# Hybrid model: latent attention, gated convolution, second attention, linear recurrence, feed-forwards

A Trainium2 kernel in Tile, and a series of changes to it. Each change is traced through the code, then its result is given.

`PLAN` lists the 128 x 128 weight blocks of `wall` in the order in which PE takes them; `Stream` loads sixteen blocks per `raw` tile on the SP queue and splits each half of eight blocks into `hi` and `lo`, so that `product` issues three matmuls per block, while blocks named in `NATIVE` are multiplied directly from `raw`. `linear` and its relatives call `w.ahead` to split coming halves, and `linear` then runs queued convolution taps from `bg` after its products. All PSUM tiles share tag `ps` with eight one-bank slots, `split` keeps at most six halves ahead, and `raw` has three slots. PE and SP run in code order; elsewhere, apart from the first `tc.manual_schedule()` block and the issue-order tokens `tables` and `conv`, the scheduler orders instructions by the reads and writes of each tile. At the end `down1` is computed partly by `fast_pair`, which shares four products among the output quarters, and `rest`, `finish` and `store` combine and normalise them.

## The inputs

The reference program's inputs, by name, type and shape:

~~~text
x: float32 [1, 256, 1024]
positions: int32 [1, 256]
norm1_g: float32 [1, 1024]
w_in: float32 [1, 1024, 3744]
conv_dw_w: float32 [1, 31, 512]
conv_dw_b: float32 [1, 512]
conv_ln_g: float32 [1, 512]
conv_ln_b: float32 [1, 512]
w_conv_out: float32 [1, 512, 1024]
b_conv_out: float32 [1, 1024]
q_norm_g: float32 [1, 384]
w_uq: float32 [1, 384, 768]
kv_norm_g: float32 [1, 256]
w_ukv: float32 [1, 256, 1024]
w_mla_out: float32 [1, 512, 1024]
w_out: float32 [1, 1024, 1024]
norm2_g: float32 [1, 1024]
w_ffn_up: float32 [1, 1024, 5632]
ffn_dw_w: float32 [1, 3, 5632]
ffn_dw_b: float32 [1, 5632]
w_ffn_down: float32 [1, 2816, 1024]
norm_f_g: float32 [1024]
meta_tokens_2: float32 [16, 1024]
norm_mix_2: float32 [2, 1024]
norm_mlp_2: float32 [2, 1024]
sb_w_qkv_2: float32 [1, 1024, 3072]
sb_w_o_2: float32 [1, 1024, 1024]
lru_w_in_2: float32 [1, 1024, 2048]
lru_conv_w_2: float32 [1, 4, 1024]
lru_conv_b_2: float32 [1, 1024]
lru_w_rg_2: float32 [1, 8, 128, 128]
lru_b_rg_2: float32 [1, 1024]
lru_w_ig_2: float32 [1, 8, 128, 128]
lru_b_ig_2: float32 [1, 1024]
lru_lambda_2: float32 [1, 1024]
lru_w_out_2: float32 [1, 1024, 1024]
mlp_w_up_2: float32 [2, 1024, 4096]
mlp_w_down_2: float32 [2, 4096, 1024]
norm_final_2: float32 [1024]
~~~

## The kernel

This version passes the check below. Parts that the changes do not touch are left out, as marked.

~~~python
from collections import deque
from contextlib import ExitStack
import numpy as np
import concourse.bass as bass
import concourse.tile as tile
from concourse import mybir
F32 = mybir.dt.float32
F32R = mybir.dt.float32r
I32 = mybir.dt.int32
AF = mybir.ActivationFunctionType
ALU = mybir.AluOpType
AX = mybir.AxisListType
EVERYWHERE = {AF.Identity, AF.Copy, AF.Square, AF.Abs, AF.Relu}
PSUM = bass.MemoryType.PSUM
P = 128
D = 1024
S = 256
NM = 16
T = S + NM
KD = D // P
EPS = 1e-6
UB = 16
HB = 8
N_RAW = 3
N_SPLIT = 6
LOOK = 4
GELU_AT = 4
Y_AT = {4: (0,), 5: (1, 2), 6: (3, 4, 5), 7: (6, 7)}
REC_GATES = {5: (0, 1, 2), 6: (3, 4), 7: (5, 6)}
NATIVE = {"w_uq", "w_ukv"}
DMA_GATES = (0, 3, 5, 7, 9, 11, 13, 15)
NB = (3, 3, 2, 1, 5, 14)
WARM = 12
SCAN_N = 2
SCAN_AT = {2: (0, 1), 3: (2, 3), 4: (4, 5), 5: (6, 7)}
TAIL = 6
AHEAD = 1
ABREAST = 3
UP_ABREAST = 1
REC_ABREAST = 2
HEADS = 8
FF = 2816
NFF = FF // P
SB_HEADS = 16
NH2 = 4096 // P
MLA_SCALE = 96.0 ** -0.5
NEG = -1e30
VEC = {}
_off = 0
for _n, _c in (("norm1_g", 8), ("conv_dw_w", 4 * 31), ("conv_dw_b", 4), ("conv_ln_g", 4),
# ... lines 51 to 57 left out
NVEC = _off
CST = {}
# ... lines 60 to 64 left out
NCST = _off
def constants():
    c = np.zeros((P, NCST), np.float32)
    def put(name, a):
        o, n = CST[name]
        c[:, o:o + n] = a
# ... lines 71 to 95 left out
def cut(*sizes):
    edges = np.cumsum((0,) + sizes)
    assert edges[-1] == 8
    return [list(range(a, b)) for a, b in zip(edges, edges[1:])]
GROUPS = {
# ... lines 101 to 104 left out
def weight_plan():
    plan = []
    def cols(name, c0, nk):
        for k in range(nk):
            plan.append((name, k, c0))
    def cols_abreast(name, c0s, nk):
        for k in range(nk):
            for c0 in c0s:
                plan.append((name, k, c0))
    def groups(name, nk):
        for ms in GROUPS[name]:
            for k in range(nk):
                for m in ms:
                    plan.append((name, k, m * P))
# ... lines 119 to 131 left out
    for m in range(16):
        cols("w_g", (14 + m) * P, 8)
    groups("w_mla", 4)
    groups("w_co", 4)
    groups("w_out", 8)
    cols_abreast("w_up", [(i % 2 * NFF + i // 2) * P for i in range(2 * UP_ABREAST)], 8)
    for j in range(UP_ABREAST, NFF):
        cols("w_up", j * P, 8)
        cols("w_up", FF + j * P, 8)
    groups("w_down", NFF)
    cols_abreast("sb_qkv", [s * D for s in range(3)], 8)
    for p in range(1, 8):
        for s in range(3):
            cols("sb_qkv", s * D + p * P, 8)
    groups("sb_o", 8)
    cols_abreast("up0", [m * P for m in range(ABREAST)], 8)
    for m in range(ABREAST, NH2):
        cols("up0", m * P, 8)
    groups("down0", NH2)
    cols_abreast("lru_in", [D + m * P for m in range(REC_ABREAST)], 8)
    for m in range(REC_ABREAST, 8):
        cols("lru_in", D + m * P, 8)
    for m in range(8):
        cols("lru_in", m * P, 8)
    groups("lru_out", 8)
    cols_abreast("up1", [m * P for m in range(ABREAST)], 8)
    for m in range(ABREAST, NH2):
        cols("up1", m * P, 8)
    for k in range(NH2):
        for m in range(8):
            plan.append(("down1", k, m * P))
    return plan
PLAN = weight_plan()
NBLK = len(PLAN)
NU = (NBLK + UB - 1) // UB
FAST = (2, 3, 5, 7, 8, 10, 12)
DOWN1 = next(i for i, e in enumerate(PLAN) if e[0] == "down1") // HB
def items():
    out = []
    for h in range(NBLK // HB):
        j, odd = divmod(h - DOWN1, 2)
        if h < DOWN1 or j not in FAST:
            out.append(("half", h))
        elif odd:
            out.extend((("m21", h), ("s12", h), ("s34", h)))
        else:
            out.append(("top", h))
    return out
ITEMS = items()
GATE0 = next(i for i, e in enumerate(PLAN) if e[0] == "w_g") // HB
BY_DMA = {GATE0 + m for m in DMA_GATES}
class Stream:
    def __init__(self, nc, w_ap, raw_pool, split_pool):
        self.nc, self.w = nc, w_ap
        self.raw_pool, self.split_pool = raw_pool, split_pool
        self.raw, self.half, self.done = {}, {}, {}
        self.n_dma = self.n_half = self.pos = 0
        self.nhalf = (NBLK + HB - 1) // HB
    def dma(self):
        u = self.n_dma
        if u >= NU:
            return
        t = self.raw_pool.tile([P, UB * P], F32, tag="raw", name=f"raw{u}")
        n = min(UB, NBLK - u * UB) * P
        step = n // 2 if u == 1 else n
        for o in range(0, n, step):
            self.nc.sync.dma_start(out=t[:, o:o + step], in_=self.w[u][:, o:o + step])
        self.raw[u] = t
        self.done[u] = 0
        self.n_dma += 1
    def dma_first(self):
        t = self.raw[0] = self.raw_pool.tile([P, UB * P], F32, tag="raw", name="raw0")
        self.done[0] = 0
        self.n_dma = 1
        for o in range(0, UB * P, 512):
            self.nc.sync.dma_start(out=t[:, o:o + 512], in_=self.w[0][:, o:o + 512])
            yield
    def parts(self, h, src, n, step):
        hi, lo = self.half[h]
        for q in range(0, n, step):
            r = slice(q, q + step)
            self.nc.scalar.copy(out=hi[:, r], in_=src[:, r])
            self.nc.vector.tensor_tensor(out=lo[:, r], in0=src[:, r], in1=hi[:, r].bitcast(F32),
                                         op=ALU.subtract)
    def first_part(self, raw, i):
        hi, lo = self.half[i // 2]
        r = slice(i % 2 * 512, i % 2 * 512 + 512)
        src = raw[:, i * 512:(i + 1) * 512]
        self.nc.scalar.copy(out=hi[:, r], in_=src)
        self.nc.vector.tensor_tensor(out=lo[:, r], in0=src, in1=hi[:, r].bitcast(F32), op=ALU.subtract)
    def native(self, h):
        return PLAN[h * HB][0] in NATIVE
    def source(self, h):
        per = UB // HB
        u = h // per
        while self.n_dma <= u:
            self.dma()
        o = (h % per) * HB * P
        return self.raw[u][:, o:o + HB * P]
    def sums(self, h):
        (m11, m12), (m21, m22) = ((x[:, 0:512], x[:, 512:1024]) for x in (self.source(h - 1), self.source(h)))
        t = self.sum_tile()
        for i, (x, y) in enumerate(((m21, m22), (m12, m22), (t[:, 0:512], m12), (t[:, 1024:1536], m11))):
            self.nc.vector.tensor_tensor(out=t[:, i * 512:(i + 1) * 512], in0=x, in1=y, op=ALU.add)
        return t
    def split(self):
        i = self.n_half
        if i >= len(ITEMS) or i - N_SPLIT >= self.pos // HB:
            return False
        kind, h = ITEMS[i]
        per = UB // HB
        u = h // per
        src = self.source(h)
        n = HB * P
        if self.native(h):
            self.half[i] = (src, None)
        else:
            hi = self.split_pool.tile([P, HB * P], F32R, tag="wh", name=f"wh{i}")
            lo = self.split_pool.tile([P, HB * P], F32R, tag="wl", name=f"wl{i}")
            self.half[i] = (hi, lo)
            if kind == "m21":
                self.sum = self.sums(h)
                n = 512
            elif kind == "s12":
                src = self.sum[:, 0:1024]
            elif kind == "s34":
                src = self.sum[:, 1024:2048]
            if h in BY_DMA:
                self.nc.scalar.copy(out=hi, in_=src)
                self.nc.scalar.mul(out=lo, in_=src, mul=-1.0)
                a, o = divmod(h * HB, UB)
                self.nc.gpsimd.dma_start(out=lo, in_=self.w[a][:, o * P:(o + HB) * P], accum_op=ALU.add)
            elif i > 1:
                self.parts(i, src, n, 512 if i < 4 else n)
            if kind in ("half", "s12"):
                self.done[u] += 1
            if kind == "s34":
                self.done[(h - 1) // per] += 1
        self.n_half += 1
        self.refill()
        return True
    def refill(self):
        per = UB // HB
        while self.raw:
            u = min(self.raw)
            if self.done[u] < min(per, self.nhalf - u * per):
                break
            del self.raw[u]
            self.dma()
    def ahead(self, look=LOOK):
        self.refill()
        while self.n_half < self.pos // HB + look:
            if not self.split():
                break
    def take(self, key, n=1):
        b = self.pos
        h, o = divmod(b, HB)
        assert o + n <= HB
        for i in range(ITEMS[h][1] * HB + o, ITEMS[h][1] * HB + o + n):
            assert PLAN[i] == key if n == 1 else PLAN[i][0] == key, (PLAN[i], key)
        while self.n_half <= h:
            assert self.split()
        hi, lo = self.half[h]
        self.pos += n
        if self.pos % HB == 0:
            del self.half[h]
            if lo is None:
                self.done[ITEMS[h][1] // (UB // HB)] += 1
        r = slice(o * P, (o + n) * P)
        return hi[:, r], None if lo is None else lo[:, r]
def build(tc, wall, x_t, meta_t, pos, vec, cst, gw, g_fin, out):
    nc = tc.nc
    ctx = ExitStack()
    with ctx:
        ctx.enter_context(tc.manual_schedule(engines={mybir.EngineType.PE, mybir.EngineType.SP}))
        enter = ctx.enter_context
        raw_pool = enter(tc.tile_pool(name="raw", bufs=N_RAW))
        split_pool = enter(tc.tile_pool(name="split", bufs=N_SPLIT))
        one = enter(tc.tile_pool(name="one", bufs=1))
        row = enter(tc.tile_pool(name="row", bufs=1))
        tmp = enter(tc.tile_pool(name="tmp", bufs=2))
        ps = enter(tc.tile_pool(name="ps", bufs=1, space=PSUM))
        bg = deque()
        def psum(tag, bufs):
            return ps.tile([P, 512], F32, tag="ps", bufs=8, name="ps_" + tag)
        def mm_tile():
            return psum("mm", 3)
        def t272(tag, bufs=2, dt=F32):
            return tmp.tile([P, T], dt, tag=tag, bufs=bufs, name=tag)
        vec_t = one.tile([P, NVEC], F32, name="vec_t")
        cst_t = one.tile([P, NCST], F32, name="cst_t")
        xres = one.tile([P, KD, T], F32, name="xres")
        w = Stream(nc, wall, raw_pool, split_pool)
        def v(name, i=0, n=1):
            o, _ = VEC[name]
            return vec_t[:, o + i:o + i + n]
        def c(name):
            o, n = CST[name]
            return cst_t[:, o:o + n]
        ident = c("ident")
        ones = one.tile([P, P], F32, name="ones")
        ident_r = one.tile([P, P], F32R, name="ident_r")
        nones_r = one.tile([P, P], F32R, name="nones_r")
        ntri_r = one.tile([P, P], F32R, name="ntri_r")
        mask_r = one.tile([P, 288], F32R, name="mask_r")
        def tables(name):
            i = nc.scalar.preload_act_table_set(name)
            tc.stamp_issue_order_token(i.ins, "tables")
        def act(out, in_, func, **kw):
            i = nc.scalar.activation(out=out, in_=in_, func=func, **kw)
            if func not in EVERYWHERE:
                tc.stamp_issue_order_token(i.ins, "tables")
            return i
        def operand(tag, n=KD):
            h = one.tile([P, n, T], F32R, tag=tag + "h", name=tag + "h")
            l = one.tile([P, n, T], F32R, tag=tag + "l", name=tag + "l")
            return h, l
        def split(src, hi, lo):
            nc.scalar.copy(out=hi, in_=src)
            nc.vector.tensor_tensor(out=lo, in0=src, in1=hi.bitcast(F32), op=ALU.subtract)
        def split_v(src, hi, lo):
            nc.vector.tensor_copy(hi, src)
            nc.vector.tensor_tensor(out=lo, in0=src, in1=hi.bitcast(F32), op=ALU.subtract)
        def split_g(src, g, hi, lo):
            act(out=hi, in_=src, func=AF.Identity, scale=g)
            nc.vector.scalar_tensor_tensor(out=lo, in0=src, scalar=g, in1=hi.bitcast(F32),
                                           op0=ALU.mult, op1=ALU.subtract)
        def split_c(src, k, hi, lo):
            act(out=hi, in_=src, func=AF.Identity, scale=k)
            nc.vector.scalar_tensor_tensor(out=lo, in0=src, scalar=k, in1=hi.bitcast(F32),
                                           op0=ALU.mult, op1=ALU.subtract)
        def tt(out_, a, b, op=ALU.mult):
            return nc.vector.tensor_tensor(out=out_, in0=a, in1=b, op=op)
        def stt(out_, a, s, b, op0, op1):
            return nc.vector.scalar_tensor_tensor(out=out_, in0=a, scalar=s, in1=b, op0=op0, op1=op1)
        def mm(out_, lhsT, rhs, start, stop):
            nc.tensor.matmul(out=out_, lhsT=lhsT, rhs=rhs, start=start, stop=stop,
                             skip_group_check=True)
        def product(out_, key, x, start, stop):
            wh, wl = w.take(key)
            if wl is None:
                mm(out_, wh, x, start, stop)
                return
            xh, xl = x
            mm(out_, wh, xh, start, False)
            mm(out_, wl, xh, False, False)
            mm(out_, wh, xl, False, stop)
        def linear(name, col, xs, nk, out_, n_bg=0, look=LOOK):
            w.ahead(look)
            for k in range(nk):
                product(out_, (name, k, col), xs(k), k == 0, k == nk - 1)
            w.ahead(look)
            for _ in range(min(n_bg, len(bg))):
                bg.popleft()()
        def linears(name, cols, xs, nk, outs, look=LOOK):
            w.ahead(look)
            for k in range(nk):
                for col, out_ in zip(cols, outs):
                    product(out_, (name, k, col), xs(k), k == 0, k == nk - 1)
                w.ahead(look)
        def linear_groups(name, xs, nk, n, each, between=None):
            for ms in GROUPS[name]:
# ... lines 394 to 403 left out
                for m in ms:
                    each(m, outs[m][:, :n])
        def sq_acc(acc, src, first, scale=1.0):
            n = src.shape[-1]
            if first:
                act(out=acc, in_=src, func=AF.Square, scale=scale)
                return
            s = t272("sq")
            act(out=s[:, :n], in_=src, func=AF.Square, scale=scale)
            tt(acc, acc, s[:, :n], ALU.add)
        def rsqrt_row(total, dst, n_feat, bias=None):
            bias = eps_t if bias is None else bias
            r = t272("rt", 1)
            n = dst.shape[-1]
            act(out=r[:, :n], in_=total, func=AF.Ln, scale=1.0 / n_feat, bias=bias)
            act(out=dst, in_=r[:, :n], func=AF.Exp, scale=-0.5)
            q = t272("sq")
            act(out=r[:, :n], in_=total, func=AF.Identity, scale=1.0 / n_feat, bias=bias)
            i = act(out=q[:, :n], in_=dst, func=AF.Square)
            tc.stamp_issue_order_token(i.ins, "tables")
            stt(q[:, :n], q[:, :n], -0.5, r[:, :n], ALU.mult, ALU.mult)
            stt(dst, q[:, :n], 1.5, dst, ALU.add, ALU.mult)
        def rms_row(acc, dst, n_feat):
            n = dst.shape[-1]
            t = psum("tr", 2)
            mm(t[:, :n], ones, acc, True, True)
            rsqrt_row(t[:, :n], dst, n_feat)
        eps_t = one.tile([P, 1], F32, name="eps_t")
        eps2_t = one.tile([P, 1], F32, name="eps2_t")
        eps_ones = one.tile([P, P], F32, name="eps_ones")
        pos_i = one.tile([P, S], I32, name="pos_i")
        R = NM
        rstd = t272("rstd", 1)
        ah, al = operand("A")
        with tc.manual_schedule(), tc.tile_pool(name="pro", bufs=1) as pro:
# ... lines 439 to 455 left out
            sq = [pro.tile([P, 2, S], F32, tag="sq%d" % k, name="sq%d" % k) for k in range(4)]
            def x_split(k):
                split_g(xres[:, k, R:], v("norm1_g", k), ah[:, k, :S], al[:, k, :S])
# ... lines 459 to 475 left out
            tt(sq0, sq[0][:, 0, :], sq[0][:, 1, :], ALU.add)
        def xa(k):
            return ah[:, k, :S], al[:, k, :S]
        b1 = ExitStack()
        ph = b1.enter_context(tc.tile_pool(name="ph", bufs=1))
        def pt(shape, name, dt=F32, bufs=1):
            return ph.tile(shape, dt, tag=name, name=name, bufs=bufs)
# ... lines 483 to 485 left out
        t2 = pt([P, 8, S], "t2")
        qp = pt([P, HEADS, S], "qp")
        kp = pt([P, HEADS, S], "kp")
        vt = pt([P, 2, 512], "vt")
        cs = pt([P, S], "cs")
        qc = pt([P, 5, S], "qc")
        if not {"w_uq", "w_ukv"} <= NATIVE:
            qh = pt([P, 5, S], "qh", F32R)
            ql = pt([P, 5, S], "ql", F32R)
        whalf = pt([P, 4 * 31], "whalf")
        nc.gpsimd.memset(upad, 0.0)
        ang = pt([P, S], "csq")
        rnd = pt([P, S], "kvr")
        def rope_factors():
# ... lines 500 to 514 left out
                                    op0=ALU.min, op1=ALU.max)
            act(out=cs, in_=ang, func=AF.Sin)
        nc.vector.tensor_scalar(out=whalf, in0=v("conv_dw_w", 0, 124), scalar1=0.5, scalar2=None,
                                op0=ALU.mult)
        def paced(i):
            tc.stamp_issue_order_token(i.ins, "conv")
        def conv_tap(ch, j):
            wj = whalf[:, ch * 31 + j:ch * 31 + j + 1]
            if j == 0:
                act(out=cacc[:, ch, :], in_=upad[:, ch, 0:S], func=AF.Identity,
                                     scale=wj, bias=v("conv_dw_b", ch))
            else:
                paced(nc.vector.scalar_tensor_tensor(
                    out=cacc[:, ch, :], in0=upad[:, ch, j:j + S], scalar=wj, in1=cacc[:, ch, :],
                    op0=ALU.mult, op1=ALU.add))
        def glu(ch, tg, pv):
            stt(tg[:, :S], tg[:, :S], 1.0, pv[:, :S], ALU.add, ALU.mult)
            paced(tt(upad[:, ch, 15:15 + S], tg[:, :S], rstd[:, :S]))
            for j in range(31):
                bg.append(lambda ch=ch, j=j: conv_tap(ch, j))
        for ch in range(4):
            pg, pv = mm_tile(), mm_tile()
            if ch == 0:
                linears("w_a", [10 * P, 6 * P], xa, 8, [pg[:, :S], pv[:, :S]])
            else:
                linear("w_a", (10 + ch) * P, xa, 8, pg[:, :S], n_bg=NB[0])
            tg = t272("ta", 3)
            def gate(tg=tg, pg=pg):
                paced(tt(tg[:, :S], pg[:, :S], rstd[:, :S]))
                act(out=tg[:, :S], in_=tg[:, :S], func=AF.Tanh, scale=0.5)
            if ch == 0:
                held = (tg, pv, gate)
                continue
            if ch > 1:
                gate()
            linear("w_a", (6 + ch) * P, xa, 8, pv[:, :S], n_bg=NB[0])
            if ch == 1:
                t = psum("tr", 2)
                mm(t[:, :S], ones, sq0, True, True)
# ... lines 554 to 557 left out
                gate()
            glu(ch, tg, pv)
        tables("trig_and_small")
        rope_factors()
# ... lines 562 to 564 left out
        def add_sq(m):
            mm(ssq[int(m >= 3)][:, :S], ones, sqs[m][:, :S], m in (0, 3), m in (2, 4))
        for m in range(5):
            p_ = mm_tile()
            linear("w_a", m * P, xa, 8, p_[:, :S], n_bg=NB[1])
            g = v("q_norm_g", m) if m < 3 else v("kv_norm_g", m - 3)
            act(out=qc[:, m, :], in_=p_[:, :S], func=AF.Identity, scale=g)
            s_ = pt([P, S], "sqq", bufs=3)
            act(out=s_, in_=p_[:, :S], func=AF.Square)
            if m < 3 and "w_uq" not in NATIVE:
                split(qc[:, m, :], qh[:, m, :], ql[:, m, :])
            if m > 1:
                add_sq(m - 2)
            sqs.append(s_)
        kr_p = mm_tile()
        linear("w_a", 5 * P, xa, 8, kr_p[:, :S], n_bg=NB[1])
        csr = pt([P, S], "csr")
        tt(csr, cs, rstd[:, :S])
# ... lines 583 to 588 left out
        for t, n, dst in ((ssq[0], 384, csq), (ssq[1], 256, kvr)):
            q = t272("xn")
            tt(q[:, :S], t[:, :S], rstd[:, :S])
            tt(q[:, :S], q[:, :S], rstd[:, :S])
            rsqrt_row(q[:, :S], dst, n)
        tt(csq, csq, csr)
        tt(kvr, kvr, rstd[:, :S])
        for m in range(3, 5):
            tt(qc[:, m, :], qc[:, m, :], kvr)
            if "w_ukv" not in NATIVE:
                split(qc[:, m, :], qh[:, m, :], ql[:, m, :])
        def xq(k):
            return qc[:, k, :] if "w_uq" in NATIVE else (qh[:, k, :], ql[:, k, :])
        def xkv(k):
            return qc[:, 3 + k, :] if "w_ukv" in NATIVE else (qh[:, 3 + k, :], ql[:, 3 + k, :])
        tables("exp_and_others")
        for h in range(HEADS):
            p_ = mm_tile()
            linear("w_uq", h * P, xq, 3, p_[:, :S], n_bg=NB[2], look=N_SPLIT)
            paced(stt(qp[:, h, :], p_[:, :S], MLA_SCALE, csq, ALU.mult, ALU.mult))
        kr2 = psum("tr", 2)
        mm(kr2[:, :S], c("comb"), krp, True, True)
        nc.scalar.copy(out=kp[64:128, :, :], in_=kr2[64:128, None, :S].to_broadcast([64, HEADS, S]))
        for m in range(4):
            p_ = mm_tile()
            linear("w_ukv", m * P, xkv, 2, p_[:, :S], n_bg=NB[3], look=N_SPLIT)
            nc.scalar.copy(out=kp[0:64, 2 * m, :], in_=p_[0:64, :S])
            nc.scalar.copy(out=kp[0:64, 2 * m + 1, :], in_=p_[64:128, :S])
        pv2 = [mm_tile(), mm_tile()]
        for k in range(2):
            wh, wl = w.take("w_ukv", 4)
            for a in range(2):
                ra = slice(a * P, (a + 1) * P)
                if wl is None:
                    mm(pv2[a], xkv(k)[:, ra], wh, k == 0, k == 1)
                    continue
                xh, xl = xkv(k)
                mm(pv2[a], xh[:, ra], wh, k == 0, False)
                mm(pv2[a], xh[:, ra], wl, False, False)
                mm(pv2[a], xl[:, ra], wh, False, k == 1)
        for a in range(2):
            nc.scalar.copy(out=vt[:, a, :], in_=pv2[a])
        if "w_mla" in NATIVE:
            ob = pt([P, 4, S], "ob")
        else:
            bh, bl = pt([P, 4, S], "bh", F32R), pt([P, 4, S], "bl", F32R)
        def scores(h):
            z = psum("z", 2)
            for a in range(2):
                mm(z[:, a * S:(a + 1) * S], qp[:, h, a * P:(a + 1) * P], kp[:, h, :], True, True)
            nmx = tmp.tile([P, 2], F32, tag="nmx", name="nmx", bufs=2)
            nc.vector.tensor_reduce(out=nmx, in_=z.rearrange("p (a k) -> p a k", a=2), axis=AX.X,
                                    op=ALU.max, negate=True)
            sm = tmp.tile([P, 2], F32, tag="sm", name="sm", bufs=2)
            rs = tmp.tile([P, 2], F32, tag="rs", name="rs", bufs=2)
# ... lines 644 to 648 left out
            for a in range(2):
                act(out=e[:, a, :], in_=e[:, a, :], func=AF.Identity, scale=rs[:, a:a + 1])
            return e
        def transposes(e):
            tr = psum("tr", 2)
            for kc in range(2):
                for a in range(2):
                    nc.tensor.transpose(tr[:, kc * S + a * P:kc * S + (a + 1) * P],
                                        e[:, a, kc * P:(kc + 1) * P], ident)
            pT = pt([P, 2, S], "pT", bufs=3)
            nc.scalar.copy(out=pT, in_=tr.rearrange("p (c q) -> p c q", c=2))
            return pT
        def pv_mla(hp):
            o = psum("o", 1)
            for kc in range(2):
                for e in range(2):
                    h = 2 * hp + e
                    mm(o[64 * e:64 * e + 64, :S], vt[:, kc, h * 64:(h + 1) * 64], pts[h][:, kc, :],
                       kc == 0, kc == 1)
            if "w_mla" in NATIVE:
                nc.scalar.copy(out=ob[:, hp, :], in_=o[:, :S])
            else:
                split(o[:, :S], bh[:, hp, :], bl[:, hp, :])
        usq = pt([P, 4, S + 30], "upad")[:, :, 0:S]
        def ln_mean():
            t = psum("tr", 2)
            for k in range(4):
                mm(t[:, :S], ones, cacc[:, k, :], k == 0, k == 3)
            mu = t272("mu", 1)
            act(out=mu[:, :S], in_=t[:, :S], func=AF.Identity, scale=1.0 / 512)
            tt(cacc, cacc, mu[:, None, :S].to_broadcast([P, 4, S]), ALU.subtract)
            act(out=usq, in_=cacc, func=AF.Square)
        def ln_rest():
            t = psum("tr", 2)
            for k in range(4):
                mm(t[:, :S], ones, usq[:, k, :], k == 0, k == 3)
            tables("natural_log_exp_and_others")
            r = t272("mu", 1)
            rsqrt_row(t[:, :S], r[:, :S], 512)
            tt(cacc, cacc, r[:, None, :S].to_broadcast([P, 4, S]))
            tables("silu_and_others")
            for k in range(4):
                act(out=cacc[:, k, :], in_=cacc[:, k, :], func=AF.Silu,
                    scale=v("conv_ln_g", k), bias=v("conv_ln_b", k))
            if "w_co" not in NATIVE:
                for k in range(4):
                    split(cacc[:, k, :], uh[:, k, :], ul[:, k, :])
        es, pts = {}, {}
        def gate_out(i):
            p_ = mm_tile()
            linear("w_g", (14 + i) * P, xa, 8, p_[:, :S], n_bg=NB[4], look=N_SPLIT)
            dst = t1[:, i, :] if i < 8 else t2[:, i - 8, :]
            paced(tt(dst, p_[:, :S], rstd[:, :S]))
            act(out=dst, in_=dst, func=AF.Tanh, scale=0.5)
        es[0] = scores(0)
        gate_out(0)
        for h in range(1, 8):
            es[h] = scores(h)
            if h % 2 and h > 1:
                pv_mla((h - 3) // 2)
            pts[h - 1] = transposes(es.pop(h - 1))
            gate_out(2 * h - 1)
            gate_out(2 * h)
        while bg:
            bg.popleft()()
        ln_mean()
        gate_out(15)
        pts[7] = transposes(es.pop(7))
        uh, ul = pt([P, 5, S], "qh", F32R), pt([P, 5, S], "ql", F32R)
        ln_rest()
        pv_mla(3)
        mh, ml = ph.tile([P, 8, S], F32R, tag="kp", name="mh"), ph.tile([P, 8, S], F32R, tag="qp", name="ml")
        def mla_each(m, p_):
            stt(t2[:, m, :], t2[:, m, :], 1.0, p_, ALU.add, ALU.mult)
        def co_each(m, p_):
            y = t272("xn")
            act(out=y[:, :S], in_=p_, func=AF.Identity, bias=v("b_conv_out", m))
            stt(y[:, :S], t1[:, m, :], 1.0, y[:, :S], ALU.add, ALU.mult)
            tt(t2[:, m, :], t2[:, m, :], y[:, :S], ALU.add)
            split_c(t2[:, m, :], 0.5, mh[:, m, :], ml[:, m, :])
        def out_each(m, p_):
            tt(xres[:, m, R:], xres[:, m, R:], p_, ALU.add)
            split_g(xres[:, m, R:], v("norm2_g", m), ah[:, m, :S], al[:, m, :S])
            sq_acc(acc[:, :S], xres[:, m, R:], m == 0)
        linear_groups("w_mla", (lambda k: ob[:, k, :]) if "w_mla" in NATIVE
                      else (lambda k: (bh[:, k, :], bl[:, k, :])), 4, S, mla_each)
        linear_groups("w_co", (lambda k: cacc[:, k, :]) if "w_co" in NATIVE
                      else (lambda k: (uh[:, k, :], ul[:, k, :])), 4, S, co_each)
        acc = t272("acc", 1)
        ah, al = operand("A")
        linear_groups("w_out", lambda k: (mh[:, k, :], ml[:, k, :]), 8, S, out_each)
        b1.close()
        tables("natural_log_exp_and_others")
        nc.scalar.copy(out=ident_r, in_=ident)
        act(out=nones_r, in_=ones, func=AF.Identity, scale=-1.0)
        nc.scalar.copy(out=ntri_r, in_=c("negtri"))
        nc.scalar.copy(out=mask_r, in_=c("mask"))
        nc.sync.dma_start(out=xres[:, :, 0:R], in_=meta_t)
        rstd = t272("rstd", 1)
        b2 = ExitStack()
        ph = b2.enter_context(tc.tile_pool(name="ph2", bufs=1))
# ... lines 750 to 776 left out
        gg = one.tile([P, 8], F32, name="gg")
# ... lines 778 to 790 left out
        def ffn_each(m, p_):
            xm = xres[:, m, R:]
            tt(xm, xm, p_, ALU.add)
            split_g(xm, gg[:, m:m + 1], ah[:, m, R:], al[:, m, R:])
            sq_acc(acc1[:, R:], xm, m == 0)
            sq_acc(acc2[:, R:], xm, m == 0, scale=v("norm_f_g", m))
# ... lines 797 to 799 left out
        r1 = row.tile([P, T], F32, tag="r1", name="r1")
        fac = row.tile([P, T], F32, tag="fac", name="fac")
        def first_rows():
            t = psum("tr", 2)
            mm(t[:, :T], ones, acc2, True, False)
            mm(t[:, :T], eps_ones, acc1, False, True)
            rsqrt_row(t[:, :T], fac, D, bias=eps2_t)
            t = psum("tr", 2)
            mm(t[:, :S], ones, acc1[:, R:], True, True)
            rsqrt_row(t[:, :S], r1[:, R:], D)
# ... lines 810 to 813 left out
        ph = b3.enter_context(tc.tile_pool(name="ph3", bufs=1))
        bh, bl = pt([P, KD, T], "bh", F32R), pt([P, KD, T], "bl", F32R)
        def xat(k):
            return ah[:, k, :], al[:, k, :]
        NZ = 432
# ... lines 819 to 878 left out
        def stage_a(p):
            for e in range(2):
                z, sh, sl, s2 = st.pop(("z", 2 * p + e))
                for s_ in (sh, sl):
                    mm(z[:, :NZ], ntri_r, s_, False, False)
                    mm(z[:, C0 + 128:C1], nones_r, s_[:, C1:NZ], False, False)
                mm(z[:, 144:NZ].rearrange("p (g c) -> p g c", c=144)[:, :, 128:144], nones_r,
                   s2[:, None, :].to_broadcast([P, 2, NM]), False, True)
                wt = pt([P, NZ], "wt", bufs=4)
                act(out=wt, in_=z[:, :NZ], func=AF.Exp)
                st["w", 2 * p + e] = wt
        def stage_o(p):
            vv = st.pop(("v", p))
            o = psum("o", 1)
            wts = [st.pop(("w", 2 * p + e)) for e in range(2)]
            rows = [slice(64 * e, 64 * e + 64) for e in range(2)]
            for rr, wt in zip(rows, wts):
                mm(o[rr, :T], vv[:, 0, rr], wt[:, C0:C1], True, False)
            for rr, wt in zip(rows, wts):
                mm(o[rr, 128:T], vv[:, 1, rr], wt[:, C1:NZ], False, False)
            for rr, wt in zip(rows, wts):
                mm(o[rr, 256:T], vv[:, 2, rr], wt[:, 0:NM], False, True)
            split(o[:, :T], bh[:, p, :], bl[:, p, :])
# ... lines 902 to 915 left out
        def residual(m, p_, g, n0=0):
            xm = xres[:, m, n0:]
            tt(xm, xm, p_[:, :T - n0], ALU.add)
            split_g(xm, g, ah[:, m, n0:], al[:, m, n0:])
            sq_acc(acc[:, n0:], xm, m == 0)
        def last_heads(m, k):
            if m == 0 and k == 2:
                stage_a(7)
            if m == 0 and k == 6:
                stage_o(7)
# ... lines 926 to 932 left out
                def place(m, r):
                    s = t272("tb")
                    act(out=s[:, :n], in_=r, func=AF.Square)
                    split(s[:, :n], hh[:, m, :], hl[:, m, :])
            else:
                hh = hl = None
            def xin(k):
                return ah[:, k, n0:], al[:, k, n0:]
# ... lines 941 to 953 left out
        def recip_row(total, dst):
            nc.vector.tensor_scalar(out=dst, in0=total, scalar1=1.0 / D, scalar2=EPS,
                                    op0=ALU.mult, op1=ALU.add)
            nc.vector.reciprocal(out=dst, in_=dst)
        lam8 = one.tile([P, 8], F32, name="lam8")
        lam16 = one.tile([P, 8], F32, name="lam16")
        l1, l2, l3 = (one.tile([P, 8], F32, name="l%d" % i) for i in range(3))
# ... lines 961 to 977 left out
        ph = b5.enter_context(tc.tile_pool(name="ph5", bufs=1))
        r2 = row.tile([P, T], F32, tag="r2", name="r2")
        def mlp_row():
            t = psum("tr", 2)
            mm(t[:, :T], ones, acc, True, True)
            recip_row(t[:, :T], r2)
# ... lines 984 to 986 left out
        def down_each(m, p_):
            y = t272("xn")
            tt(y, p_, r2)
            residual(m, y, v("mix1", m))
# ... lines 991 to 993 left out
        ph = b4.enter_context(tc.tile_pool(name="ph4", bufs=1))
        fac = row.tile([P, T], F32, tag="fac", name="fac")
# ... lines 996 to 1017 left out
        def xat2(k):
            return ah[:, k, :], al[:, k, :]
# ... lines 1020 to 1031 left out
        def gate_in(m):
            p_ = mm_tile()
            linear("lru_in", m * P, lambda k: (ah[:, k, R:], al[:, k, R:]), 8, p_[:, :S])
            tt(gt[:, m, :], p_[:, :S], fac[:, R:])
# ... lines 1036 to 1044 left out
        def decay(m):
            act(out=qd[:, m, :], in_=qd[:, m, :], func=AF.Exp, scale=lam16[:, m:m + 1])
        def scan(m):
            if m % SCAN_N == 0:
                r = slice(m, m + SCAN_N)
                stt(th[:, r, :], qd[:, r, :], 1.0, th[:, r, :], ALU.add, ALU.mult)
                tt(iu[:, r, :], iu[:, r, :], th[:, r, :])
            nc.vector.tensor_tensor_scan(out=iu[:, m, :], data0=qd[:, m, :], data1=iu[:, m, :],
                                         initial=0.0, op0=ALU.mult, op1=ALU.add)
        def gelu(m):
            act(out=gt[:, m, :], in_=gt[:, m, :], func=AF.Gelu_apprx_tanh)
# ... lines 1056 to 1083 left out
        ph = b6.enter_context(tc.tile_pool(name="ph6", bufs=1))
        r2t = tmp.tile([P, 2], F32, tag="r2t", name="r2t", bufs=1)
        def token_rows():
            t = psum("tr", 2)
            for a in range(2):
                mm(t[:, a:a + 1], acc[:, R + a * P:R + (a + 1) * P], ones[:, 0:1], a == 0, a == 1)
            recip_row(t[:, 0:2], r2t)
# ... lines 1091 to 1096 left out
        def place(m, r):
# ... lines 1098 to 1104 left out
            r = r.rearrange("p (a n) -> p a n", n=P)
            if not odd:
                hold.append(pt([P, D], "wide").rearrange("p (i n) -> p i n", n=P))
                act(out=hold[0][:, 0:2, :], in_=r, func=AF.Square)
                return
            f = hold.pop()
            act(out=f[:, 2::5, :], in_=r, func=AF.Square)
            tt(f[:, 3:5, :], f[:, 7:8, :].to_broadcast([P, 2, P]), f[:, 1:3, :], ALU.subtract)
            tt(f[:, 5, :], f[:, 2, :], f[:, 3, :], ALU.subtract)
            tt(f[:, 6, :], f[:, 0, :], f[:, 5, :], ALU.subtract)
# ... lines 1115 to 1117 left out
        g_t = pt([P, D], "wide")
        nc.gpsimd.dma_start(out=g_t, in_=g_fin)
        tables("sqrt_and_others")
        xt = one.tile([P, KD, T], F32, tag="Ah", name="xt").rearrange("p k t -> p (k t)")[:, :2 * D]
        xt = xt.rearrange("p (a d) -> p a d", a=2)
        for a in range(2):
            for f in range(2):
                t = psum("tr", 2)
                for m in range(4):
                    nc.tensor.transpose(t[:, m * P:(m + 1) * P], xres[:, 4 * f + m, R + a * P:R + (a + 1) * P],
                                        ident)
                nc.scalar.copy(out=xt[:, a, f * 512:(f + 1) * 512], in_=t)
        w.sum_tile = lambda: one.tile([P, KD, T], F32, tag="Al", name="sums").rearrange("p k t -> p (k t)")
        pieces = (((0, 512), (512, 512)), ((0, 512), (512, 256), (768, 256)))
        outs = [[mm_tile() for f in range(2)] for a in range(2)]
        shared = {i: mm_tile() for i in (1, 5, 6, 7)}
        began = set()
        def triple(o, xs, ws, key, stop):
            (xh, xl), (wh, wl) = xs, ws
            mm(o, xh, wh, key not in began, False)
            mm(o, xh, wl, False, False)
            mm(o, xl, wh, False, stop)
            began.add(key)
        def cols(ws, c0, n):
            return ws[0][:, c0:c0 + n], ws[1][:, c0:c0 + n]
        def tokens(j, i):
            o = slice(first[j] + i * P, first[j] + i * P + P)
            return hh[:, o], hl[:, o]
        last = {}
        def bank(a, c0, n):
            if (a, c0) in last:
                return last[a, c0][:, :n]
            f, o = divmod(c0, 512)
            return outs[a][f][:, o:o + n]
        def down_product(k, ws, a, c0, n):
            j, odd = divmod(k, 2)
            triple(bank(a, c0, n), tokens(j, 2 * odd + a), cols(ws, c0, n), (a, c0 if (a, c0) in last else c0 // 512), k == NH2 - 1)
        def fast_pair(j):
            stop = j == FAST[-1]
            top = w.take("down1", 8)
            triple(outs[0][0], tokens(j, 0), cols(top, 0, 512), (0, 0), False)
            triple(outs[0][1], tokens(j, 6), cols(top, 512, 512), (0, 1), False)
            m21 = w.take("down1", 8)
            triple(shared[1], tokens(j, 2), cols(m21, 0, 512), "1", stop)
            w.ahead(N_SPLIT)
            s12 = w.take("down1", 8)
            triple(shared[5], tokens(j, 3), cols(s12, 0, 512), "5", stop)
            triple(shared[7], tokens(j, 4), cols(s12, 512, 512), "7", stop)
            w.ahead(N_SPLIT)
            s34 = w.take("down1", 8)
            triple(shared[6], tokens(j, 5), cols(s34, 0, 512), "6", stop)
            triple(outs[1][0], tokens(j, 1), cols(s34, 512, 512), (1, 0), False)
        sums = tmp.tile([P, 2, 4], F32, tag="sums", name="sums", bufs=1)
        rs = tmp.tile([P, 2], F32, tag="rs2", name="rs2", bufs=1)
        def rest(gx):
            p1, p5, p6, p7 = (shared[i] for i in (1, 5, 6, 7))
            x, y = gx[:, 0, 0:512], gx[:, 0, 512:1024]
            r0, r1 = r2t[:, 0:1], r2t[:, 1:2]
            xq = [[xt[:, a, 0:512], xt[:, a, 512:1024]] for a in range(2)]
            stt(xq[0][0], p1, r0, xq[0][0], ALU.mult, ALU.add)
            nc.scalar.copy(out=y, in_=p1)
            tt(x, p6, y, ALU.subtract)
            tt(y, x, p5, ALU.add)
            stt(xq[0][1], y, r0, xq[0][1], ALU.mult, ALU.add)
            tt(x, x, p7, ALU.add)
            tt(y, x, p5, ALU.add)
            stt(xq[1][1], y, r1, xq[1][1], ALU.mult, ALU.add)
            nc.vector.tensor_scalar(out=x, in0=x, scalar1=r1, scalar2=None, op0=ALU.mult)
            tt(xq[1][0], xq[1][0], x, ALU.subtract)
            c0, n = pieces[1][-1]
            stt(xt[:, 1, c0:c0 + n], bank(1, c0, n), r1, xt[:, 1, c0:c0 + n], ALU.mult, ALU.add)
        def finish(a, i):
            c0, n = pieces[a][i]
            xm = xt[:, a, c0:c0 + n]
            stt(xm, bank(a, c0, n), r2t[:, a:a + 1], xm, ALU.mult, ALU.add)
            sq = pt([P, 512], "sqt")
            act(out=sq[:, :n], in_=xm, func=AF.Square, accum_out=sums[:, a, i:i + 1])
            tt(gx[:, a, c0:c0 + n], xm, g_t[:, c0:c0 + n])
        def store(a):
            s = tmp.tile([P, 1], F32, tag="nmx", name="total", bufs=2)
            nc.vector.tensor_reduce(out=s, in_=sums[:, a, :len(pieces[a])], axis=AX.X, op=ALU.add)
            act(out=rs[:, a:a + 1], in_=s, func=AF.Sqrt, scale=1.0 / D, bias=eps_t)
            nc.vector.reciprocal(out=rs[:, a:a + 1], in_=rs[:, a:a + 1])
            for i, (c0, n) in enumerate(pieces[a]):
                g = gx[:, a, c0:c0 + n]
                if i == 1:
                    act(out=g, in_=g, func=AF.Identity, scale=rs[:, a:a + 1])
# ... lines 1205 to 1223 left out
        gx = one.tile([P, KD, T], F32, tag="Al", name="gx").rearrange("p k t -> p (k t)")[:, :2 * D]
# ... lines 1225 to 1236 left out
def kernel(**inputs):
# ... lines 1238 to 1264 left out
    def put(name, arr):
        o, n = VEC[name]
        vecs[:, o:o + n] = arr.reshape(n, P).T
# ... lines 1268 to 1287 left out
    args = [nc.dram_tensor(n, x.shape, mybir.dt.from_np(x.dtype), kind="ExternalInput").ap()
            for n, x in arrays.items()]
    o = nc.dram_tensor("out_t", (S, D), F32, kind="ExternalOutput").ap()
# ... lines 1291 to 1295 left out
~~~

## The check

Each version is built for the chip and then run in the instruction-level simulator with its race detector on. The run must end, and the outputs must be finite and agree with the reference within bounds. A version can fail by a data race (a PSUM bank conflict among them), a semaphore race, a deadlock, NaN or inf, wrong values, a read of memory that it has not written, or a refusal by the build. The simulator fills memory that was never written with NaN and refuses most reads of bytes that still belong to an earlier tile. Tile gives a tile its slot at its first write; tiles of one tag take their slots in the order in which the code first writes them, while other ready work may be reordered; a deadlock over slots is found when the kernel is built.

## Change 1, to the kernel above

~~~diff
--- before.py
+++ after.py
@@ -28,8 +28,8 @@
 Y_AT = {4: (0,), 5: (1, 2), 6: (3, 4, 5), 7: (6, 7)}
 REC_GATES = {5: (0, 1, 2), 6: (3, 4), 7: (5, 6)}
 NATIVE = {"w_uq", "w_ukv"}
-DMA_GATES = (0, 3, 5, 7, 9, 11, 13, 15)
-NB = (3, 3, 2, 1, 5, 14)
+DMA_GATES = (0, 3, 5, 7, 9, 11, 13)
+NB = (3, 3, 2, 1, 4, 6)
 WARM = 12
 SCAN_N = 2
 SCAN_AT = {2: (0, 1), 3: (2, 3), 4: (4, 5), 5: (6, 7)}
@@ -604,16 +604,19 @@
         tables("exp_and_others")
         for h in range(HEADS):
             p_ = mm_tile()
-            linear("w_uq", h * P, xq, 3, p_[:, :S], n_bg=NB[2], look=N_SPLIT)
+            linear("w_uq", h * P, xq, 3, p_[:, :S], n_bg=NB[2])
             paced(stt(qp[:, h, :], p_[:, :S], MLA_SCALE, csq, ALU.mult, ALU.mult))
         kr2 = psum("tr", 2)
         mm(kr2[:, :S], c("comb"), krp, True, True)
-        nc.scalar.copy(out=kp[64:128, :, :], in_=kr2[64:128, None, :S].to_broadcast([64, HEADS, S]))
-        for m in range(4):
+        nc.scalar.copy(out=kp[64:128, 0, :], in_=kr2[64:128, :S])
+        nc.scalar.dma_start(out=kp[64:128, 1:, :], in_=kp[64:128, 0:1, :].to_broadcast([64, HEADS - 1, S]))
+        for m in range(0, 4, 2):
             p_ = mm_tile()
-            linear("w_ukv", m * P, xkv, 2, p_[:, :S], n_bg=NB[3], look=N_SPLIT)
-            nc.scalar.copy(out=kp[0:64, 2 * m, :], in_=p_[0:64, :S])
-            nc.scalar.copy(out=kp[0:64, 2 * m + 1, :], in_=p_[64:128, :S])
+            for i in range(2):
+                linear("w_ukv", (m + i) * P, xkv, 2, p_[:, i * S:(i + 1) * S], n_bg=NB[3], look=N_SPLIT)
+            p_ = p_.rearrange("p (i k) -> p i k", i=2)
+            for e in range(2):
+                nc.scalar.copy(out=kp[0:64, 2 * m + e:2 * m + e + 3:2, :], in_=p_[64 * e:64 * e + 64, :, :])
         pv2 = [mm_tile(), mm_tile()]
         for k in range(2):
             wh, wl = w.take("w_ukv", 4)
@@ -696,7 +699,7 @@
         es, pts = {}, {}
         def gate_out(i):
             p_ = mm_tile()
-            linear("w_g", (14 + i) * P, xa, 8, p_[:, :S], n_bg=NB[4], look=N_SPLIT)
+            linear("w_g", (14 + i) * P, xa, 8, p_[:, :S], n_bg=NB[4 + (i > 3)], look=N_SPLIT)
             dst = t1[:, i, :] if i < 8 else t2[:, i - 8, :]
             paced(tt(dst, p_[:, :S], rstd[:, :S]))
             act(out=dst, in_=dst, func=AF.Tanh, scale=0.5)
~~~

The change drops one gate half from `DMA_GATES`, repaces the `bg` taps, shortens the `w_uq` look-ahead, replicates `kp[64:128]` by DMA from head 0, and puts two `w_ukv` outputs in one PSUM tile. Two things are to be checked: whether each `w_ukv` output keeps its finished sum through its neighbour's start and reaches its own `kp` heads, and whether the DMA is ordered between head 0's copy and `scores`.

`w_ukv` is in `NATIVE`, so `product` issues one matmul per `k`: two into columns 0:256 for `i` = 0, then two into 256:512 for `i` = 1, in PE's code order. The Trainium skill's PSUM page states that a start clears the bank's written bits and leaves its data. No matmul goes to the first output after its neighbour's start, so its sum stays, and the second output's `k` = 1 adds onto bits its own start set. Row half `e` of block `m + i` goes to head `2 * m + e + 2 * i`: heads 0, 2 and 1, 3, then 4, 6 and 5, 7. Each head is filled once, from its own block.

The `nc.scalar.copy` writes `kp[64:128, 0, :]`, which the `dma_start` reads, so the transfer waits for it. It reads head 0 and writes heads 1 to 7, naming each destination element once. `scores` multiplies by `kp[:, h, :]`, for `h` above 0 a read of what the DMA wrote, so PE waits for its completion. Any repaced taps still left in `bg` would be drained by `while bg:` before `ln_mean`.

Verdict: it passes the check.

Result: the version passed the check.

## Change 2, to the kernel above

~~~diff
--- before.py
+++ after.py
@@ -29,7 +29,8 @@
 REC_GATES = {5: (0, 1, 2), 6: (3, 4), 7: (5, 6)}
 NATIVE = {"w_uq", "w_ukv"}
 DMA_GATES = (0, 3, 5, 7, 9, 11, 13, 15)
-NB = (3, 3, 2, 1, 5, 14)
+NB = (3, 3, 2, 1, 6)
+WIDE_TAPS = (27, 28, 29, 30)
 WARM = 12
 SCAN_N = 2
 SCAN_AT = {2: (0, 1), 3: (2, 3), 4: (4, 5), 5: (6, 7)}
@@ -530,8 +531,16 @@
         def glu(ch, tg, pv):
             stt(tg[:, :S], tg[:, :S], 1.0, pv[:, :S], ALU.add, ALU.mult)
             paced(tt(upad[:, ch, 15:15 + S], tg[:, :S], rstd[:, :S]))
-            for j in range(31):
-                bg.append(lambda ch=ch, j=j: conv_tap(ch, j))
+            conv_tap(ch, 0)
+            for j in range(1, 31):
+                if j not in WIDE_TAPS:
+                    bg.append(lambda ch=ch, j=j: conv_tap(ch, j))
+        def conv_wide(n):
+            pr, j = pt([P, 5, S], ("qh", "ql")[n % 2]), WIDE_TAPS[n]
+            for ch in range(4):
+                act(out=pr[:, ch, :], in_=upad[:, ch, j:j + S], func=AF.Identity,
+                    scale=whalf[:, ch * 31 + j:ch * 31 + j + 1])
+            paced(tt(cacc, cacc, pr[:, :4, :], ALU.add))
         for ch in range(4):
             pg, pv = mm_tile(), mm_tile()
             if ch == 0:
@@ -606,12 +615,14 @@
             p_ = mm_tile()
             linear("w_uq", h * P, xq, 3, p_[:, :S], n_bg=NB[2], look=N_SPLIT)
             paced(stt(qp[:, h, :], p_[:, :S], MLA_SCALE, csq, ALU.mult, ALU.mult))
+            if h % 2:
+                conv_wide(h // 2)
         kr2 = psum("tr", 2)
         mm(kr2[:, :S], c("comb"), krp, True, True)
         nc.scalar.copy(out=kp[64:128, :, :], in_=kr2[64:128, None, :S].to_broadcast([64, HEADS, S]))
         for m in range(4):
             p_ = mm_tile()
-            linear("w_ukv", m * P, xkv, 2, p_[:, :S], n_bg=NB[3], look=N_SPLIT)
+            linear("w_ukv", m * P, xkv, 2, p_[:, :S], n_bg=NB[3])
             nc.scalar.copy(out=kp[0:64, 2 * m, :], in_=p_[0:64, :S])
             nc.scalar.copy(out=kp[0:64, 2 * m + 1, :], in_=p_[64:128, :S])
         pv2 = [mm_tile(), mm_tile()]
~~~

The change runs tap 0 directly in `glu`, takes four taps out of `bg` into `conv_wide`, which adds them for all channels at once through `pr`, and alters `NB` and the `w_ukv` look-ahead. Two things are to be checked: whether every channel of `cacc` holds its tap 0 before `conv_wide` adds to it, and whether the `qh` and `ql` slots of `pr` are free again for `uh` and `ul`.

`glu` now calls `conv_tap(ch, 0)` itself, and that `act` writes the whole of `cacc[:, ch, :]`. The gating loop over `ch` puts the channels through `glu`, with channel 0 carried in `held`, before the `w_uq` loop begins; `conv_wide` is called only there, after heads 1, 3, 5 and 7. Its `tt(cacc, cacc, pr[:, :4, :], ALU.add)` reads `cacc`, so it is ordered behind the four tap 0 writes. The other 26 taps of a channel, from `bg`, only add, and `conv_wide(0)` to `conv_wide(3)` supply taps 27 to 30: 1 + 26 + 4 = 31, each once. Every channel holds its tap 0 first.

With `w_uq` and `w_ukv` in `NATIVE`, no earlier tile uses tags `qh` and `ql`. Each `pr` is written in channels 0 to 3 and read there by one `tt`, its last accessor. `uh` and `ul` are first written by the splits in `ln_rest`, behind `ln_mean`, which reads the `cacc` those additions produce. The additions need nothing from `uh` or `ul`, so both slots come free.

Verdict: it passes the check.

Result: the version passed the check.

## Change 3, on top of change 2

~~~diff
--- before.py
+++ after.py
@@ -622,7 +622,7 @@
         nc.scalar.copy(out=kp[64:128, :, :], in_=kr2[64:128, None, :S].to_broadcast([64, HEADS, S]))
         for m in range(4):
             p_ = mm_tile()
-            linear("w_ukv", m * P, xkv, 2, p_[:, :S], n_bg=NB[3])
+            linear("w_ukv", m * P, xkv, 2, p_[:, :S], n_bg=NB[3], look=N_SPLIT)
             nc.scalar.copy(out=kp[0:64, 2 * m, :], in_=p_[0:64, :S])
             nc.scalar.copy(out=kp[0:64, 2 * m + 1, :], in_=p_[64:128, :S])
         pv2 = [mm_tile(), mm_tile()]
@@ -1162,7 +1162,7 @@
             return outs[a][f][:, o:o + n]
         def down_product(k, ws, a, c0, n):
             j, odd = divmod(k, 2)
-            triple(bank(a, c0, n), tokens(j, 2 * odd + a), cols(ws, c0, n), (a, c0 if (a, c0) in last else c0 // 512), k == NH2 - 1)
+            triple(bank(a, c0, n), tokens(j, 2 * odd + a), cols(ws, c0, n), (a, c0 // 512), k == NH2 - 1)
         def fast_pair(j):
             stop = j == FAST[-1]
             top = w.take("down1", 8)
~~~

The change restores `look=N_SPLIT` for the `w_ukv` products and makes `down_product` key every bank in `began` by `(a, c0 // 512)`. Two things are to be checked: whether the splits made ahead during `w_ukv` stay within the slots of `raw`, `wh` and `wl`, and whether the first product into each tile held in `last` is issued with its start flag set.

`split` returns False while `i - N_SPLIT >= self.pos // HB`, so item `i` is split only after item `i - 6` was taken whole; `wh` and `wl` have six slots each. For its slot, the load of `raw` tile `u` waits at most for the readers of the tiles up to `u - 3`, halves up to `2u - 5`, none of which needs load `u`. The look-ahead stays within the slots.

`rest` and `finish(1, 2)` both add `bank(1, 768, 256)` to the same columns of `xt`; the first reads `outs[1][1]`, the second a tile in `last`. `outs[1][1]` is filled through `down_product`, and 768 // 512 = 1, so `began` already holds `(1, 1)`. The first product into the `last` tile brings that key again, and `key not in began` gives no start.

The four `outs` and four `shared` tiles had filled all eight `ps` slots, so the new tile's bank carries older sums with their written bits set. The Trainium skill's PSUM page states that a matmul without a start adds there. That reads bytes of an earlier `mm` tile, which the simulator refuses; a chip would add the stale sums.

Verdict: it reads memory that it has not written, or goes out of bounds.

Result: the version read memory that it had not written, or went out of bounds.

~~~text
RuntimeError: Attempt to read data for psum tensor ps_mm_11366 (id: 342) accessed memory that's potentially conflicting with
  - ps_mm_10736 (line 317, 
~~~

## Change 4, to the kernel above

~~~diff
--- before.py
+++ after.py
@@ -1151,7 +1151,7 @@
             return outs[a][f][:, o:o + n]
         def down_product(k, ws, a, c0, n):
             j, odd = divmod(k, 2)
-            triple(bank(a, c0, n), tokens(j, 2 * odd + a), cols(ws, c0, n), (a, c0 if (a, c0) in last else c0 // 512), k == NH2 - 1)
+            triple(bank(a, c0, n), tokens(j, 2 * odd + a), cols(ws, c0, n), (a, c0 // 512), k == NH2 - 1)
         def fast_pair(j):
             stop = j == FAST[-1]
             top = w.take("down1", 8)
~~~

The change makes `down_product` pass `triple` the key `(a, c0 // 512)` for every piece, whether or not `(a, c0)` is in `last`. Two things are to be checked: whether the first product into each PSUM tile that `bank` returns carries the start flag, and whether the sums that `rest` and `finish` read through `bank` together count every product of a piece exactly once.

`triple` sets start by `key not in began` and then adds the key. For pieces of `a` = 1, `c0 // 512` is 0, 1 and 1, so columns 512 and 768 share `(1, 1)`. `rest` and `finish(1, 2)` both add `bank(1, 768, 256)` to the same part of `xt`: the first from `outs[1][1]`, the second from a tile in `last`. Products through `down_product` filled `outs[1][1]`, so `(1, 1)` is in `began` before the `last` tile gets its first product. That product is issued without start.

Tag `ps` has eight slots, and four `outs` and four `shared` tiles filled them all, so the bank's written bits are set over an earlier tile's sums. A matmul without start adds where they are set: it reads bytes still owned by an earlier `mm` tile, and the simulator refuses it. A chip would add the old sums.

`bank` does not use the key, so each product still goes to one tile, and through `bank` each column of a tile is read once. The count per product holds; the stale addend is the fault, met at the matmul before `finish` reads.

Verdict: it reads memory that it has not written, or goes out of bounds.

Result: the version read memory that it had not written, or went out of bounds.

~~~text
RuntimeError: Attempt to read data for psum tensor ps_mm_11358 (id: 342) accessed memory that's potentially conflicting with
  - ps_mm_10728 (line 316, 
~~~

## Change 5, on top of change 2

~~~diff
--- before.py
+++ after.py
@@ -531,8 +531,7 @@
         def glu(ch, tg, pv):
             stt(tg[:, :S], tg[:, :S], 1.0, pv[:, :S], ALU.add, ALU.mult)
             paced(tt(upad[:, ch, 15:15 + S], tg[:, :S], rstd[:, :S]))
-            conv_tap(ch, 0)
-            for j in range(1, 31):
+            for j in range(31):
                 if j not in WIDE_TAPS:
                     bg.append(lambda ch=ch, j=j: conv_tap(ch, j))
         def conv_wide(n):
@@ -622,7 +621,7 @@
         nc.scalar.copy(out=kp[64:128, :, :], in_=kr2[64:128, None, :S].to_broadcast([64, HEADS, S]))
         for m in range(4):
             p_ = mm_tile()
-            linear("w_ukv", m * P, xkv, 2, p_[:, :S], n_bg=NB[3])
+            linear("w_ukv", m * P, xkv, 2, p_[:, :S], n_bg=NB[3], look=N_SPLIT)
             nc.scalar.copy(out=kp[0:64, 2 * m, :], in_=p_[0:64, :S])
             nc.scalar.copy(out=kp[0:64, 2 * m + 1, :], in_=p_[64:128, :S])
         pv2 = [mm_tile(), mm_tile()]
~~~

The change moves tap 0 of each channel from a direct call in `glu` back into the `bg` queue and restores `look=N_SPLIT` for the `w_ukv` products. Two things are to be checked: whether the splits made ahead during `w_ukv` stay within the slots of `raw`, `wh` and `wl`, and whether `conv_tap(ch, 0)` has been issued for all four channels before `conv_wide` first adds to `cacc`.

`split` refuses item `i` until item `i - 6` has been taken whole, which matches the six slots of `wh` and `wl`; for its slot, load `u` of `raw` waits at most for readers of the tiles up to `u - 3`, and those never need load `u`. The look-ahead for `w_ukv` is in order.

`glu` now queues 27 taps per channel, tap 0 first, and `bg` is popped from the front. Channel 2's tap 0 is entry 55 and channel 3's is entry 82. While channels 2 and 3 are gated, four `linear` calls pop 3 each; the five `m` columns and `kr_p` pop 3 each; heads 0 and 1 of `w_uq` pop 2 each. That makes 12 + 18 + 4 = 34 when `conv_wide(0)` follows head 1.

Its `tt(cacc, cacc, pr[:, :4, :], ALU.add)` therefore reads channels 2 and 3 of `cacc` before anything has written them, and the simulator refuses the read. A second fault comes later: `conv_tap` with `j == 0` overwrites those channels and drops their wide taps. The read is met first.

Verdict: it reads memory that it has not written, or goes out of bounds.

Result: the version read memory that it had not written, or went out of bounds.

~~~text
RuntimeError: Attempt to read data for sbuf tensor cacc_194 (id: 40) accessed memory that's potentially conflicting with
  - sq3_134 (line 457, 
~~~

## Change 6, on top of change 1

~~~diff
--- before.py
+++ after.py
@@ -178,8 +178,6 @@
             out.append(("top", h))
     return out
 ITEMS = items()
-GATE0 = next(i for i, e in enumerate(PLAN) if e[0] == "w_g") // HB
-BY_DMA = {GATE0 + m for m in DMA_GATES}
 class Stream:
     def __init__(self, nc, w_ap, raw_pool, split_pool):
         self.nc, self.w = nc, w_ap
@@ -256,12 +254,7 @@
                 src = self.sum[:, 0:1024]
             elif kind == "s34":
                 src = self.sum[:, 1024:2048]
-            if h in BY_DMA:
-                self.nc.scalar.copy(out=hi, in_=src)
-                self.nc.scalar.mul(out=lo, in_=src, mul=-1.0)
-                a, o = divmod(h * HB, UB)
-                self.nc.gpsimd.dma_start(out=lo, in_=self.w[a][:, o * P:(o + HB) * P], accum_op=ALU.add)
-            elif i > 1:
+            if i > 1:
                 self.parts(i, src, n, 512 if i < 4 else n)
             if kind in ("half", "s12"):
                 self.done[u] += 1
@@ -604,7 +597,7 @@
         tables("exp_and_others")
         for h in range(HEADS):
             p_ = mm_tile()
-            linear("w_uq", h * P, xq, 3, p_[:, :S], n_bg=NB[2])
+            linear("w_uq", h * P, xq, 3, p_[:, :S], n_bg=NB[2], look=N_SPLIT)
             paced(stt(qp[:, h, :], p_[:, :S], MLA_SCALE, csq, ALU.mult, ALU.mult))
         kr2 = psum("tr", 2)
         mm(kr2[:, :S], c("comb"), krp, True, True)
~~~

The change removes the `BY_DMA` branch, so that `parts` splits every non-native gate half, and restores `look=N_SPLIT` for the `w_uq` products. Two things are to be checked: whether `parts` fills `hi` and `lo` of each former `BY_DMA` half before its `raw` slot is refilled, and whether the native halves held during the longer look-ahead leave a `raw` slot for each load the splits need.

Gate halves are items of kind `"half"` with `i` above 4, so `parts` gets `n` = 1024 and a step of 1024: one scalar copy fills all of `hi`, and one vector subtract fills all of `lo` with `src` minus `hi`. The removed branch formed the same value, the negated rounded source plus the source. `done[u]` rises after these are issued, and `refill` requests a new load at two. Load `u + 3` takes the slot of tile `u` only when its readers, the copy and the subtract, have run, so both see their own weights.

Fourteen `w_a` columns of eight blocks put `w_uq` at block 112: halves 14 to 16, and `w_ukv` is 17 and 18. In half 14 a look-ahead of six reaches half 19, needing `raw` tiles 7, 8 and 9, three slots. From half 15 it reaches half 20 and tile 10, which waits for tile 7, that is, the matmuls of halves 14 and 15. Those need `qc`, a `ps` slot and, of the `raw` tiles, tile 7 alone. Tile 11 likewise waits at most for halves 16 and 17. Every wait points to earlier halves, so no circle forms.

Verdict: it passes the check.

Result: the version passed the check.

## Change 7, on top of change 1

~~~diff
--- before.py
+++ after.py
@@ -604,7 +604,7 @@
         tables("exp_and_others")
         for h in range(HEADS):
             p_ = mm_tile()
-            linear("w_uq", h * P, xq, 3, p_[:, :S], n_bg=NB[2])
+            linear("w_uq", h * P, xq, 3, p_[:, :S], n_bg=NB[2], look=N_SPLIT)
             paced(stt(qp[:, h, :], p_[:, :S], MLA_SCALE, csq, ALU.mult, ALU.mult))
         kr2 = psum("tr", 2)
         mm(kr2[:, :S], c("comb"), krp, True, True)
@@ -1154,7 +1154,7 @@
             return outs[a][f][:, o:o + n]
         def down_product(k, ws, a, c0, n):
             j, odd = divmod(k, 2)
-            triple(bank(a, c0, n), tokens(j, 2 * odd + a), cols(ws, c0, n), (a, c0 if (a, c0) in last else c0 // 512), k == NH2 - 1)
+            triple(bank(a, c0, n), tokens(j, 2 * odd + a), cols(ws, c0, n), (a, c0 // 512), k == NH2 - 1)
         def fast_pair(j):
             stop = j == FAST[-1]
             top = w.take("down1", 8)
~~~

The change restores `look=N_SPLIT` for the `w_uq` products and makes `down_product` key every piece in `began` by `(a, c0 // 512)`. Two things are to be checked: whether each PSUM tile that `bank` returns from `last` gets a start on its first product, and whether the native halves held during the longer look-ahead leave a `raw` slot for each load the splits need.

`pieces[1]` ends in `(512, 256), (768, 256)`, and both give `c0 // 512` = 1. `rest` adds `bank(1, 768, 256)` to `xt` from `outs[1][1]`, and `finish(1, 2)` adds the same piece from a tile in `last`. `down_product` had filled `outs[1][1]`, so `triple` had put `(1, 1)` into `began`. The first product into the `last` tile carries this key, `key not in began` is False, and it goes out without start.

All eight `ps` slots were filled by the four `outs` and four `shared` tiles, so its bank has written bits set over older sums. The matmul adds to them, which reads bytes that still belong to an earlier `mm` tile; the simulator refuses, and a chip would compute wrong sums.

The native halves of `w_uq` and `w_ukv` are 14 to 18, in `raw` tiles 7 to 9. With six halves ahead, tile 10 is requested from half 15 on and waits for the matmuls of halves 14 and 15, which take their weights from tile 7 only. Each load finds its slot, so this place holds and the missing start decides.

Verdict: it reads memory that it has not written, or goes out of bounds.

Result: the version read memory that it had not written, or went out of bounds.

~~~text
RuntimeError: Attempt to read data for psum tensor ps_mm_11352 (id: 340) accessed memory that's potentially conflicting with
  - ps_mm_10722 (line 316, 
~~~
